# A change to a kernel

A Trainium2 kernel in raw Bass. Each change is traced through the code before it is run; then its result is given, and at the end why.

## The inputs

From the reference program:

~~~python
D_MODEL = 1024
BATCH = 1
SEQ = 256
DEPTH = 2
HEAD_DIM = 64
ROPE_THETA = 10000.0
NORM_EPS = 1e-6
Q_BLOCK = 128
D_FF = 2816
A_HEADS = 4
IDX_HEADS = 4
IDX_DIM = 64
DSA_TOPK_MAX = 256
B_HEADS = 4
MOBA_BLOCK = 256
MOBA_TOPK = 3
C_HEADS = 8
C_GROUPS = 2
C_REP = C_HEADS // C_GROUPS
CMP_BLOCK = 32
CMP_STRIDE = 16
CMP_HIDDEN = 128
SLC_BLOCK = 64
SLC_TOPN = 16
WINDOW = 512
FORCE_SCORE = 1e30
N_BRANCH = 3
A_WIDTH = A_HEADS * HEAD_DIM
B_WIDTH = B_HEADS * HEAD_DIM
C_WIDTH = C_HEADS * HEAD_DIM
IN_SIZES = (A_WIDTH, 2 * HEAD_DIM, IDX_HEADS * IDX_DIM, IDX_DIM, IDX_HEADS, 3 * B_WIDTH, C_WIDTH, 6 * C_GROUPS * HEAD_DIM, 3 * C_HEADS, N_BRANCH * D_MODEL)
IN_COLS = sum(IN_SIZES)
kernel_name = 'hybrid_dsa_moba_nsa_macaron'
_drawn_inputs = setup_inputs
def setup_inputs(seed: int = 0) -> dict:
    key = jax.random.key(seed)
    k = jax.random.split(key, 22)
    L, D = DEPTH, D_MODEL
    def nrm(kk, shape, fan_in):
        return jax.random.normal(kk, shape, jnp.float32) * (fan_in ** -0.5)
    def gain(kk, shape):
        return 1.0 + 0.05 * jax.random.normal(kk, shape, jnp.float32)
    cmp_in = CMP_BLOCK * HEAD_DIM
    return {
        'x': jax.random.normal(k[0], (BATCH, SEQ, D), jnp.float32),
        'ffn1_norm': gain(k[1], (L, D)),
        'ffn1_w_gate': nrm(k[2], (L, D, D_FF), D),
        'ffn1_w_up': nrm(k[3], (L, D, D_FF), D),
        'ffn1_w_down': nrm(k[4], (L, D_FF, D), D_FF),
        'mix_norm': gain(k[5], (L, D)),
        'w_in': nrm(k[6], (L, D, IN_COLS), D),
        'cmp_pos_k': 0.1 * jax.random.normal(k[7], (L, CMP_BLOCK, HEAD_DIM), jnp.float32),
        'cmp_w1_k': nrm(k[8], (L, cmp_in, CMP_HIDDEN), cmp_in),
        'cmp_w2_k': nrm(k[9], (L, CMP_HIDDEN, HEAD_DIM), CMP_HIDDEN),
        'cmp_pos_v': 0.1 * jax.random.normal(k[10], (L, CMP_BLOCK, HEAD_DIM), jnp.float32),
        'cmp_w1_v': nrm(k[11], (L, cmp_in, CMP_HIDDEN), cmp_in),
        'cmp_w2_v': nrm(k[12], (L, CMP_HIDDEN, HEAD_DIM), CMP_HIDDEN),
        'w_branch_a': nrm(k[13], (L, A_WIDTH, D), A_WIDTH),
        'w_branch_b': nrm(k[14], (L, B_WIDTH, D), B_WIDTH),
        'w_branch_c': nrm(k[15], (L, C_WIDTH, D), C_WIDTH),
        'w_out': nrm(k[16], (L, D, D), D),
        'ffn2_norm': gain(k[17], (L, D)),
        'ffn2_w_gate': nrm(k[18], (L, D, D_FF), D),
        'ffn2_w_up': nrm(k[19], (L, D, D_FF), D),
        'ffn2_w_down': nrm(k[20], (L, D_FF, D), D_FF),
        'final_norm': gain(k[21], (D,)),
    }
def setup_inputs(seed=0):
    import zlib
    import numpy as np
    out = dict(_drawn_inputs(seed))
    spreads = {}
    factors = {'cmp_pos_k': 8.0}
    for name, (base, spread) in spreads.items():
        noise = np.random.default_rng([zlib.crc32(name.encode()), seed]).standard_normal(out[name].shape)
        drawn = base * np.exp(spread * noise) if base else spread * noise
        out[name] = jnp.asarray(drawn.astype(out[name].dtype))
    for name, factor in factors.items():
        out[name] = (out[name] * factor).astype(out[name].dtype)
    return out
~~~

## The kernel

This version passes the check below. Parts that the changes do not touch are left out, as marked.

~~~python
from contextlib import ExitStack
import numpy as np
import concourse.bass as bass
from concourse import mybir
F32 = mybir.dt.float32
F32R = mybir.dt.float32r
BF16 = mybir.dt.bfloat16
ALU = mybir.AluOpType
ACT = mybir.ActivationFunctionType
AX_X = mybir.AxisListType.X
ds = bass.ds
P = 128
SEQ, D, DFF, DEPTH = 256, 1024, 2816, 2
NT = SEQ // P
KD = D // P
HD = 64
# ... lines 17 to 30 left out
SLAB = 2048
FSTEP = 256
NSTEP = DFF // FSTEP
FFN_SLABS = 3 * NSTEP
MIX_SLABS = 33
LAYER_SLABS = 2 * FFN_SLABS + MIX_SLABS
# ... lines 37 to 40 left out
NQB, NKB, NRB = 10, 8, 16
# ... lines 42 to 54 left out
SCORE_ORDER = [(1, 0), (0, 1), (3, 0), (2, 1), (1, 1), (0, 0), (3, 1), (2, 0)]
PAIRS = ["I", "C", "B", "S0", "W0", "S1", "W1", "A"]
ENDS = ["B", "W0", "W1", "A"]
SLOTS = [0, 1, 2, 3, 4, 5, 6, None, 7, None]
def pair_at(e):
    return SLOTS[e] if 0 <= e < len(SLOTS) else None
FIRST = [(0, 0, 1), (0, 1, 1), (0, 2, 1), (0, 3, 1), (1, 0, 1), (1, 1, 1), (1, 2, 2), (2, 0, 2), (2, 2, 2)]
PIECE = {p[:2]: n for n, p in enumerate([p for p in FIRST if p[1] + p[2] < 4])}
LAST_PIECE = {p[0]: p[1] for p in FIRST}
HEAD_COLS = {0: (0, 1), 2: (2, 3), 4: (4, 5), 5: (6, 7)}
X_PARTS = ((0, 256), (256, 256), (512, 512))
LAST_ORDER = [0, 2, 1, 3]
V_STEPS = 246
SETUP_WARM, SETUP_G = 1, 19
def build(nc, x_in, ffn1_w_gate, ffn1_w_up, ffn1_w_down, w_in, cmp_w1_k, cmp_w2_k, cmp_w1_v, cmp_w2_v,
          w_branch_a, w_branch_b, w_branch_c, w_out, ffn2_w_gate, ffn2_w_up, ffn2_w_down, final_norm,
          rows_dram, cos_t, sin_t, out):
    ctx = ExitStack()
    with ctx:
        def sb(name, shape, dt=F32):
            return ctx.enter_context(nc.sbuf_tensor(name, shape, dt))
        def sem(name):
            return ctx.enter_context(nc.semaphore(name))
        raw = sb("raw", [P, 3, SLAB])
        whi = sb("whi", [P, 3, SLAB], F32R)
        wlo = sb("wlo", [P, 3, SLAB], F32R)
        x = sb("x", [P, NT, D])
        ht_hi = sb("ht_hi", [P, KD, SEQ], F32R)
        ht_lo = sb("ht_lo", [P, KD, SEQ], F32R)
        at_hi = sb("at_hi", [P, 2, SEQ], F32R)
        at_lo = sb("at_lo", [P, 2, SEQ], F32R)
# ... lines 86 to 91 stand in the diff
        gate = gr[:, :].rearrange("p (t b c) -> p t b c", t=NT, b=3)
        rs = gr[:, 0:NT * NRB * P].rearrange("p (t b c) -> p t b c", t=NT, b=NRB)
        cmpm = gr[:, NT * NRB * P:NT * NRB * P + 1024].rearrange("p (v j c) -> p v j c", v=2, j=16)
        q_t = sb("q_t", [P, NQB, SEQ])
        k_t = sb("k_t", [P, NKB, SEQ])
        prob_all = sb("prob", [P, 2 * 1536])
        prob = prob_all[:, :].rearrange("p (b c) -> p b c", b=2)
        p_t = sb("p_t", [P, 3, 512])
        hid_rows = p_t[:, 2, 0:P]
        w1_k = sb("w1_k", [P, 1024])
        w1 = [[v.rearrange("p (j c) -> p j c", j=8) for v in halves] for halves in
              ((w1_k[:, :], gr[:, 512:1536]),
               (prob_all[:, 1024:2048], p_t[:, 0:2, :].rearrange("p f c -> p (f c)")))]
        pc_t = w1_k[:, 0:SEQ]
        sc_t = w1_k[:, SEQ:2 * SEQ]
        qn_t = prob[:, 1, 512:1536].rearrange("p (b c) -> p b c", b=4)
        bt_hi = sb("bt_hi", [P, 2, SEQ], F32R)
        bt_lo = sb("bt_lo", [P, 2, SEQ], F32R)
        cos_s = sb("cos_s", [P, NT, HD])
        sin_s = sb("sin_s", [P, NT, HD])
        rtmp = prob[:, 0, 0:NT * 8 * HD].rearrange("p (t h c) -> p t h c", t=NT, h=8)
        xg = gr[:, D:3 * D].rearrange("p (m c) -> p m c", m=4)
        last_ms = sb("last_ms", [P, 2 * NT])
        warm = sb("warm", [P, 1])
        ident = sb("ident", [P, P])
        ident_b = sb("ident_b", [P, P], BF16)
        fold = sb("fold", [P, 64])
        cmask = sb("cmask", [P, NT, SEQ])
        kmask_b = sb("kmask_b", [P, NT, CPAD], BF16)
        valid = sb("valid", [P, NT])
        hsel = sb("hsel", [P, 8])
# ... lines 123 to 144 left out
        v_blk = scr[:, 512:1024].rearrange("p (h c) -> p h c", h=8)
        ps = ctx.enter_context(nc.psum_tensor("ps", [P, 8, 512], F32))
        def gain(l, n, k):
            c = (n % 3 * DEPTH + l + n // 3) * KD + k
            return cols[:, c:c + 1]
        def pos_c(l, v):
            c = 3 * DEPTH * KD + (v * DEPTH + l) * 16
# ... lines 152 to 154 left out
        def w2v(l):
            return w2_all[:, l, 2, :]
        raw_in = [sem(f"raw_in{n}") for n in range(3)]
        hi_done = sem("hi_done")
        lo_done = sem("lo_done")
        slab_used = sem("slab_used")
        waited = sem("waited")
        x_in_sb = [sem(f"x_in{n}") for n in range(3)]
        ones_in = sem("ones_in")
        first_in = [sem(f"first_in{n}") for n in range(len(FIRST) - 3)]
        first_hi = sem("first_hi")
        head_ps = sem("head_ps")
        head_hi = sem("head_hi")
        first_lo = sem("first_lo")
        warmed = sem("warmed")
        rows_in = sem("rows_in")
        tables_in = sem("tables_in")
        setup_pe = sem("setup_pe")
        setup_v = sem("setup_v")
        setup_g = sem("setup_g")
        setup_w = sem("setup_w")
        w1_in = [sem(f"w1_in{v}") for v in range(2)]
        compressed_ps = sem("compressed_ps")
        x_new = sem("x_new")
        xt_ps = sem("xt_ps")
        hth = sem("hth")
        htl = sem("htl")
        ssq_done = sem("ssq_done")
        rstd_ready = sem("rstd_ready")
        sub_out = sem("sub_out")
# ... lines 185 to 190 stand in the diff
        fill_ps = sem("fill_ps")
        fill_a = sem("fill_a")
        v_step = sem("v_step")
        cg_done = sem("cg_done")
        cmp_ps = sem("cmp_ps")
        gelu_t = sem("gelu_t")
        gate_t = sem("gate_t")
        gate_ready = sem("gate_ready")
        sc_ps = sem("sc_ps")
        cscores_ps = sem("cscores_ps")
        cscores_out = sem("cscores_out")
        exp_done = sem("exp_done")
        exp_half = sem("exp_half")
        odd_done = sem("odd_done")
        pt_ps = sem("pt_ps")
        pt_a = sem("pt_a")
        o_ps = sem("o_ps")
        heads_hi = sem("heads_hi")
        ot_ps = sem("ot_ps")
        ot_h = sem("ot_h")
        y_ps = sem("y_ps")
        out_done = sem("out_done")
        last_msq = sem("last_msq")
        last_rstd = sem("last_rstd")
        xg_done = sem("xg_done")
        scaled_out = [sem(f"scaled_out{m}") for m in range(4)]
        at_step = {}
        def ends(l, f):
            return l == DEPTH - 1 and f == 1
        def first_bank(f):
# ... lines 221 to 227 left out
        def of(s):
            return s if isinstance(s, tuple) else (0, s)
# ... lines 230 to 234 left out
        def wait_used(eng, l, s):
            i, c = of(s)
            eng.wait_ge(slab_used, l * LAYER_SLABS + i * 3 + (c + 1 + 3))
# ... lines 238 to 250 left out
            if t == 0:
                return ps[:, 4, :].rearrange("p (j e c) -> p j e c", j=2, e=2)
            return ps[:, 2:4, :].rearrange("p e (j c) -> p j e c", j=2)
        def score_head(t, h):
            return score_views(t)[:, h // 2, h % 2, :]
        def prob_view(b, t):
            a, w = (0, P) if t == 0 else (512, SEQ)
            return prob[:, b, a:a + 4 * w].rearrange("p (h c) -> p h c", h=4)
        def heads_of(pair):
            if pair == "A":
                return QBLK["A"], KBLK["A"], 0, lambda h: A_V, A_Q
            if pair == "I":
                return QBLK["I"], KBLK["I"], 0, None, None
            if pair == "B":
                return QBLK["B"], KBLK["B"], 1, lambda h: B_V + h * HD, B_Q
            g = int(pair[1])
            v = C_VS if pair[0] == "S" else C_VW
            return QBLK["R"] + 2 * g, KBLK[pair[0]] + g, 0, lambda h: v + g * HD, C_Q + g * 4 * HD
        PT_FILLS = [(0, 0), (1, 0), (1, 1)]
        def fills_before(e):
            return 0 if e <= 1 else 1 + 3 * (e - 2)
        def pt_bank(e, f):
            return 6 if f == 1 else 4 if f == 2 and e >= 6 else 5
        PT_LAYER = fills_before(len(PAIRS))
        HID_T, K_OUT, V_OUT = slice(256, 320), slice(320, 352), slice(352, 416)
        def heads_bank(n):
            return 5 if n == 3 else 7
        def heads_parts(n):
            return ((at_hi, at_lo), (bt_hi, bt_lo), (ht_hi[:, 4:6, :], ht_lo[:, 4:6, :]),
                    (ht_hi[:, 6:8, :], ht_lo[:, 6:8, :]))[n]
        def products_to(e):
# ... lines 282 to 291 stand in the diff
        def fill_bank(f):
            return 4 + f % 4 if f < T1 else (4 + f - T1 - 2) if 2 <= f - T1 < 6 else 2 + (f - T1) % 2
        def copy_fill(copy, f):
            bank = fill_bank(f)
            if f >= len(FILLS):
                v = f - len(FILLS)
                for g in range(2):
                    src = ps[g * HD:(g + 1) * HD, bank, 0:SEQ]
                    copy(kvs[0:HD, v, g, :], src, 1.0)
                    copy(kvs[HD:P, v, g, 0:SEQ - 1], src[:, 1:SEQ], 1.0)
                return
            _, kind, b = FILLS[f]
            if kind == "pair":
                for g in range(2):
                    for half in range(2):
                        copy(k_t[half * HD:(half + 1) * HD, b + g, :], ps[g * HD:(g + 1) * HD, bank, 0:SEQ], 1.0)
                return
            into = qn_t if kind == "n" else k_t if kind == "k" else q_t
            copy(into[:, b:b + 2, :].rearrange("p b c -> p (b c)"), ps[:, bank, :], ATT_SCALE if kind in ("n", "qs") else 1.0)
        def load_x(eng, n):
            c0, w = X_PARTS[n]
            eng.dma_start(x[:, :, c0:c0 + w], x_in[:, :, c0:c0 + w].rearrange("a (t p) d -> p (a t) d", p=P))\
                .then_inc(x_in_sb[n], 16)
        def load_piece(eng, p, parts=(0, 1)):
            s, r0, nk = p
            v = raw[:, s, piece_cols(p)].rearrange("p (k c) -> p k c", k=nk)
            row, col = 512 * (s % 2) + r0 * P, FSTEP * (s // 2)
            done = first_in[PIECE[p[:2]]] if p[:2] in PIECE else raw_in[s]
            for j in parts:
                part = (ffn1_w_gate, ffn1_w_up)[j][ds(0, 1), ds(row, nk * P), ds(col, FSTEP)].rearrange("a (k p) c -> p (a k) c", p=P)
                eng.dma_start(v[:, :, j * FSTEP:(j + 1) * FSTEP], part).then_inc(done, 16)
# ... lines 323 to 333 left out
        def _(dve):
# ... lines 335 to 342 left out
            def convert(l, s, w=SLAB):
                wait_raw(dve, l, s)
                wait_hi(dve, l, s)
                i, c = of(s)
                wait_used(dve, l, (i, c - 3))
                n = slot(s)
                nc.vector.tensor_tensor(wlo[:, n, 0:w], raw[:, n, 0:w], whi[:, n, 0:w].bitcast(F32),
                                        ALU.subtract).then_inc(lo_done, 1)
            def convert_piece(p):
# ... lines 352 to 358 left out
                nc.vector.tensor_tensor(wlo[:, s, c], raw[:, s, c], whi[:, s, c].bitcast(F32), ALU.subtract)\
                    .then_inc(first_lo if p[:2] in PIECE else lo_done, 1)
            def prep(l, n, banks, blocks=range(4), cols_of=None):
                for k in cols_of or [2 * b + j for b in blocks for j in range(2)]:
                    if l == n == k == 0:
                        dve.wait_ge(head_hi, 1)
                    elif head_block(l, n, k // 2):
                        dve.wait_ge(hth, k + 1)
                    elif k % 2 == 0:
                        dve.wait_ge(hth, (l * 3 + n) * KD + k + 2)
                    src = turned_x(l, n, k, banks)
                    nc.vector.scalar_tensor_tensor(ht_lo[:, k, :], src, gain(l, n, k),
                                                   ht_hi[:, k, :].bitcast(F32), ALU.mult,
                                                   ALU.subtract).then_inc(htl, 1)
            def residual(l, n, bank0, factor, last_slab, banks=None):
                for g in range(4):
                    if g == 2 and banks:
                        convert(l, last_slab + 2)
                        prep(l, n + 1, banks, [0])
                    half, t = g // 2, g % 2
                    if g < 3:
                        dve.wait_ge(sub_out, (l * 3 + n) * 3 + g + 1)
                    else:
                        wait_used(dve, l, last_slab)
                    xv = x[:, t, half * 512:(half + 1) * 512]
                    nc.vector.scalar_tensor_tensor(xv, ps[:, bank0 + g, :], factor, xv, ALU.mult,
                                                   ALU.add).then_inc(x_new, 1)
                if banks:
                    prep(l, n + 1, banks, [1])
            def products(l, f, i):
# ... lines 389 to 403 stand in the diff
                    dve.wait_ge(head_ps, 1)
                    dve.wait_ge(setup_v, 1)
                    nc.vector.tensor_scalar(ht_hi[:, 0, :], turned_x(0, 0, 0, (2, 3)), gain(0, 0, 0), None, ALU.mult)\
                        .then_inc(head_hi, 1)
                    prep(l, n, (2, 3), cols_of=(0,))
                    for m, p in enumerate(FIRST):
                        convert_piece(p)
                        if m < 4:
                            if m != 1:
                                prep(l, n, (2, 3), cols_of=(m or 1,))
                        elif m < 6:
                            prep(l, n, (2, 3), [m - 2])
                    dve.wait_ge(setup_g, SETUP_G)
# ... lines 417 to 441 stand in the diff
                    dve.wait_ge(tables_in, TABLE_DMAS * 16)
                dve.wait_ge(proj_done, l * 12 + 2 * u + 2)
                for c0, nh, b0, part in ROPE[u]:
                    src = pr[:, :, c0:c0 + nh * HD].rearrange("p t (h c) -> p t h c", h=nh)
                    if nh == 1:
                        dst = rs[:, :, b0:b0 + 1, part * HD:part * HD + HD]
                    else:
                        dst = rs[:, :, b0:b0 + nh // 2, :].rearrange("p t b (e c) -> p t (b e) c", e=2)
                    tmp = rtmp[:, :, 0:nh, :]
                    cb = cos_s[:, :, :].unsqueeze(2).broadcast_to([P, NT, nh, HD])
                    sb_ = sin_s[:, :, :].unsqueeze(2).broadcast_to([P, NT, nh, HD])
                    own(l)
                    step(nc.vector.tensor_tensor(dst, src, cb, ALU.mult))
                    step(nc.vector.tensor_tensor(tmp[:, :, :, 0:32], src[:, :, :, 32:64], sb_[:, :, :, 0:32],
                                                 ALU.mult))
                    step(nc.vector.tensor_tensor(tmp[:, :, :, 32:64], src[:, :, :, 0:32], sb_[:, :, :, 32:64],
                                                 ALU.mult))
                    own(l)
                    step(nc.vector.tensor_tensor(dst, dst, tmp, ALU.add))
                at_step["rope", u] = count[0]
            def fill_out(l, f):
                dve.wait_ge(fill_ps, l * NFILL + f + 1)
                copy_fill(lambda o, i, k: step(nc.vector.tensor_scalar(o, i, k, None, ALU.mult)), f)
                at_step["fill", f] = count[0]
            def cmp_windows(l):
                dve.wait_ge(fill_a, l * 7 + 7)
                own(l)
                for v in range(2):
                    for g in range(2):
                        for a in range(2):
# ... lines 472 to 496 left out
            def compressed_out(l):
                dve.wait_ge(cmp_ps, l * 3 + 3)
                src = ps[:, 7, K_OUT].rearrange("p (g c) -> p g c", g=2)
                step(nc.vector.tensor_copy(kc_t[0:64, :, 0, :], src[0:64]))
                step(nc.vector.tensor_copy(kc_t[64:P, :, 1, :], src[64:P]), ("kc",))
# ... lines 502 to 527 left out
            def scaled(l, e, t):
                pair, b = PAIRS[e], e % 2
                own(l)
                if pair == "C":
                    dve.wait_ge(exp_done, l * 2 + 2)
                    src = prob[:, b, 0:256].rearrange("p (h c) -> p h c", h=16)
                    step(nc.vector.tensor_reduce(den[:, b, :], src, AX_X, ALU.add))
# ... lines 535 to 540 left out
                    step(nc.vector.tensor_tensor(src, src, rden[:, b, :].unsqueeze(2).broadcast_to([P, 16, CPAD]),
# ... lines 542 to 565 left out
            def heads_rest(l, n):
                dve.wait_ge(heads_hi, l * 4 + n + 1)
                hi, lo = (v[:, :, :].rearrange("p j c -> p (j c)") for v in heads_parts(n))
                step(nc.vector.tensor_tensor(lo, ps[:, heads_bank(n), :], hi.bitcast(F32), ALU.subtract), ("heads", n))
# ... lines 570 to 592 left out
            def gated(l, br, g):
# ... lines 594 to 602 left out
                else:
                    wait_used(dve, l, FFN_SLABS + (M_A, M_B, M_C + half)[br])
# ... lines 605 to 611 left out
            def turned_rest(l, n):
                k, bank = 2 * n, 4 + n
                dve.wait_ge(ot_h, l * 4 + n + 1)
                step(nc.vector.tensor_tensor(ht_lo[:, k:k + 2, :].rearrange("p k c -> p (k c)"), ps[:, bank, :],
                                             ht_hi[:, k:k + 2, :].rearrange("p k c -> p (k c)").bitcast(F32),
                                             ALU.subtract), ("turned", n))
            def mixer(l):
                S = FFN_SLABS
# ... lines 620 to 622 left out
                for m in range(2, 14):
                    convert(l, S + m, last_width.get(S + m, SLAB))
# ... lines 625 to 629 left out
                convert(l, S + 14)
# ... lines 631 to 638 left out
                convert(l, S + 15)
                hidden_rows(l)
                convert(l, S + 16)
# ... lines 642 to 644 left out
                convert(l, S + 17)
                rounds = [0, 0, 1, 1, 1, 1, 1, 3, 0, 0]
                done = 0
                for e in range(len(SLOTS)):
# ... lines 649 to 658 left out
                    if e > 0 and not late:
                        convert(l, S + 17 + e)
# ... lines 661 to 667 left out
                    if late:
                        convert(l, S + 17 + e)
# ... lines 670 to 672 left out
                convert(l, S + 27)
                for g in range(4):
                    gated(l, 1, g)
                convert(l, S + 28)
                gated(l, 0, 0)
                gated(l, 0, 1)
                convert(l, S + 29)
# ... lines 680 to 687 left out
                convert(l, S + 30)
                convert(l, S + 31)
                for n in range(2, 4):
                    turned_rest(l, n)
                for m in range(32, 34):
                    convert(l, S + m)
# ... lines 694 to 700 left out
            nc.vector.memset(scr[:, 0:256], float(np.uint32(0x3F803F80).view(np.float32))).then_inc(ones_in, 1)
# ... lines 702 to 809 left out
        def _(eng):
            eng.dma_start(rows[:, :], rows_dram).then_inc(rows_in, 16)
            load_piece(eng, FIRST[0], (1,))
            def convert(l, s, w=SLAB):
                wait_raw(eng, l, s)
                i, c = of(s)
                wait_used(eng, l, (i, c - 3))
                n = slot(s)
                nc.scalar.activation(whi[:, n, 0:w], raw[:, n, 0:w], ACT.Copy).then_inc(hi_done, 1)
            def convert_piece(p):
                s, c = p[0], piece_cols(p)
                if p[:2] in PIECE:
                    eng.wait_ge(first_in[PIECE[p[:2]]], 32)
                else:
                    wait_raw(eng, 0, s)
                nc.scalar.activation(whi[:, s, c], raw[:, s, c], ACT.Copy)\
                    .then_inc(first_hi if p[:2] in PIECE else hi_done, 1)
            def squares(p):
                for t in range(NT):
                    nc.scalar.activation(p_t[:, t, :].bitcast(BF16), x[:, t, :], ACT.Square,
                                         accum_out=ssq[:, t:t + 1]).then_inc(ssq_done, 1)
            def prep(l, n, banks, blocks=range(4), cols_of=None):
                for k in cols_of or [2 * b + j for b in blocks for j in range(2)]:
                    if l == n == k == 0:
                        eng.sem_inc(hth, 1)
                        continue
                    if head_block(l, n, k // 2) and k % 2 == 0:
                        eng.wait_ge(head_ps, k // 2 + 1)
                    else:
                        eng.wait_ge(xt_ps, (l * 3 + n) * 4 + k // 2 + 1)
                    src = turned_x(l, n, k, banks)
                    nc.scalar.activation(ht_hi[:, k, :], src, ACT.Copy,
                                         scale=gain(l, n, k)).then_inc(hth, 1)
                if 3 in blocks and cols_of is None:
                    squares(l * 3 + n)
            def silu(l, f, i, first):
                r, s0 = l * 2 + f, f * (FFN_SLABS + MIX_SLABS)
# ... lines 847 to 858 stand in the diff
                    for m, p in enumerate(FIRST):
                        convert_piece(p)
                        if m == 0:
                            eng.wait_ge(setup_v, 1)
                        if m in HEAD_COLS:
                            prep(l, n, (2, 3), cols_of=HEAD_COLS[m])
                        if m == 6:
                            squares(0)
                else:
                    prep(l, n, (2, 3) if f == 0 else (4, 5))
# ... lines 869 to 889 stand in the diff
                w = 512 if u < 5 else LASTU
                wait_used(eng, l, FFN_SLABS + (2 * u + 1 if u < 5 else 12))
                for t in range(NT):
                    nc.scalar.activation(pr[:, t, u * 512:u * 512 + w], ps[:, 2 * (u % 2) + t, 0:w], ACT.Copy,
                                         scale=rstd[:, t:t + 1]).then_inc(proj_done, 1)
            def gates(l, w):
                wait_used(eng, l, FFN_SLABS + 14 + 2 * w)
                for t in range(NT):
                    nc.scalar.activation(gate[:, t, w // 2, (w % 2) * 512:(w % 2 + 1) * 512], ps[:, t, :], ACT.Tanh,
                                         scale=hrstd[:, t:t + 1]).then_inc(gate_t, 1)
            def exps(l, e, before=None):
                pair, b = PAIRS[e], e % 2
                if pair == "I":
                    eng.wait_ge(sc_ps, l * len(PAIRS) + e + 1)
                    for t in range(NT):
                        o = prob_view(b, t).rearrange("p (j e) c -> p j e c", e=2)
                        ins = nc.scalar.activation(o, score_views(t), ACT.Relu, scale=IDX_SCALE)
                    ins.then_inc(exp_done, 1)
                    return
                wait_step(eng, l, ("max", e, 0))
                if pair == "C":
                    pv = prob[:, b, 0:256]
                    nc.scalar.activation(pv, pv, ACT.Exp).then_inc(exp_done, 1)
                    return
                if e == 2:
                    wait_step(eng, l, ("index", 1))
                for t in range(NT):
                    if t == 1:
                        wait_step(eng, l, ("max", e, 1))
                        if before is not None and before >= 2:
                            prob_out(l, before, 1)
# ... lines 921 to 927 left out
            def prob_out(l, e, f):
                eng.wait_ge(pt_ps, l * PT_LAYER + fills_before(e) + f + 1)
                if PAIRS[e] == "C":
                    nc.scalar.activation(pc_t, ps[:, pt_bank(e, f), 0:SEQ], ACT.Copy).then_inc(pt_a, 1)
# ... lines 932 to 934 left out
                nc.scalar.activation(p_t[:, f, :], ps[:, pt_bank(e, f), :], ACT.Copy).then_inc(pt_a, 1)
            def heads_out(l, n):
                eng.wait_ge(o_ps, l * 6 + products_to(PAIRS.index(ENDS[n])))
                if n >= 2:
                    wait_used(eng, l, FFN_SLABS + 24)
                hi = heads_parts(n)[0]
                nc.scalar.activation(hi[:, :, :].rearrange("p j c -> p (j c)"), ps[:, heads_bank(n), :],
                                     ACT.Copy).then_inc(heads_hi, 1)
            def turned(l, n):
                k, bank = 2 * n, 4 + n
                eng.wait_ge(ot_ps, l * 4 + n + 1)
                nc.scalar.activation(ht_hi[:, k:k + 2, :].rearrange("p k c -> p (k c)"), ps[:, bank, :],
                                     ACT.Copy).then_inc(ot_h, 1)
            def mixer(l):
                S = FFN_SLABS
                prep(l, 1, (2, 3))
                last_width = {S + m: nk * LASTU for m, _, nk in M_LAST}
                for m in range(2, 14):
                    convert(l, S + m, last_width.get(S + m, SLAB))
# ... lines 954 to 958 left out
                for f in range(0, NFILL, 2):
                    if f == T1 + 1:
                        convert(l, S + 14)
# ... lines 962 to 965 left out
                    copy_fill(lambda o, i, k: copied.append(nc.scalar.activation(o, i, ACT.Copy, scale=k)), f)
                    copied.pop().then_inc(fill_a, 1)
                    copied.clear()
                convert(l, S + 15)
                convert(l, S + 16)
# ... lines 971 to 974 left out
                convert(l, S + 17)
                warm_up(ACT.Exp)
                for e in range(len(SLOTS)):
# ... lines 978 to 984 left out
                    if k == 1:
                        eng.wait_ge(cscores_ps, l + 1)
                        nc.scalar.activation(sc_t, ps[:, 4, 0:SEQ], ACT.Copy).then_inc(cscores_out, 1)
                    if e > 0:
                        convert(l, S + 17 + e)
# ... lines 990 to 999 left out
                for m in range(27, 31):
                    convert(l, S + m)
                for n in range(2):
                    turned(l, n)
                convert(l, S + 31)
                for n in range(2, 4):
                    turned(l, n)
                for m in range(32, 35):
                    convert(l, S + m)
# ... lines 1009 to 1024 left out
            for m in (1, 2):
# ... lines 1026 to 1028 left out
                nc.scalar.activation(xg[:, m, :], xg[:, m, :], ACT.Copy, scale=rstd[:, t:t + 1])\
# ... lines 1030 to 1033 left out
        def _(pe):
# ... lines 1035 to 1041 left out
            def prep(l, n, banks, blocks=range(4)):
                for b in blocks:
# ... lines 1044 to 1047 left out
                    if b >= 2:
                        pe.wait_ge(htl, (l * 3 + n) * KD + 2 * (b - 1))
# ... lines 1050 to 1056 left out
            def by_pieces(l, s, kk, k, first, banks, wh, wl, start, stop):
# ... lines 1058 to 1068 left out
                kinds = [(ht_hi, wh), (ht_hi, wl), (ht_lo, wh)]
# ... lines 1070 to 1080 left out
            def wide(l, s, k0, nk, banks, width, kstart, kstop, first=False, n=0, between={}, pieces=False):
# ... lines 1082 to 1085 left out
                for kk in range(nk):
# ... lines 1087 to 1092 left out
                    if first:
                        pe.wait_ge(htl, (l * 3 + n) * KD + k + 1)
                    for t in range(NT):
                        ins = three(ps[:, banks[t], 0:width], ht_hi[:, k, t * P:(t + 1) * P],
                                    ht_lo[:, k, t * P:(t + 1) * P], wv[:, kk, :], wr[:, kk, :],
                                    k == kstart, k == kstop)
                ins.then_inc(slab_used, 1)
            def tall(l, s, hi, lo, k0, bank0, start, stop, signal=None, between={}, bank_of=lambda g: g,
# ... lines 1101 to 1104 left out
                for g in order:
# ... lines 1106 to 1108 left out
                    for j in range(2):
                        ins = three(ps[:, bank0 + bank_of(g), :], hi[:, k0 + j, t * P:(t + 1) * P],
                                    lo[:, k0 + j, t * P:(t + 1) * P], wv[:, j, half * 512:(half + 1) * 512],
# ... lines 1112 to 1116 left out
            def gate_up(l, f, i, first=False, between={}):
                r, s0 = l * 2 + f, f * (FFN_SLABS + MIX_SLABS)
                if not first:
                    pe.wait_ge(act_done, r * (2 * NSTEP) + i * 2)
                for a in range(2):
                    s = s0 + a if first else s0 + 3 * i - 1 + a if isinstance(i, int) else (i, s0 - 1 + a)
                    b = first_bank(f) if first else 0
                    head = l == f == 0 and first
                    wide(l, s, 4 * a, 4, (b, b + 1), 512, 0, KD - 1, first, 2 * f,
                         between if a == 0 else {}, head)
            def turn(l, f, i):
                r = l * 2 + f
                pe.wait_ge(act_done, r * (2 * NSTEP) + i * 2 + 2)
                for j in range(2):
                    for t in range(NT):
                        ins = nc.tensor.transpose(ps[:, 2, j * SEQ + t * P:j * SEQ + (t + 1) * P],
                                                  act[:, t, j * P:(j + 1) * P], ident[:, :])
                ins.then_inc(at_ps, 1)
            def down(l, f, i, s, start=False, between={}, order=range(4)):
                pe.wait_ge(atl, (l * 2 + f) * NSTEP + i + 1)
                if isinstance(i, int) and i == NSTEP - 1:
                    tall(l, s, ht_hi, ht_lo, KD - 2, 4, False, True, sub_out, between, order=order)
                else:
                    tall(l, s, at_hi, at_lo, 0, 4, start, False, None, between)
            def ffn(l, f):
                s0, last = f * (FFN_SLABS + MIX_SLABS), NSTEP - 1
                banks = (2, 3) if f == 0 else (4, 5)
                if f == l == 0:
                    prep(l, 0, banks, [0])
                    idle_matmuls(2)
                    gate_up(l, f, 0, True, {1: lambda: prep(0, 0, banks, [1]), 3: lambda: prep(0, 0, banks, [2, 3])})
# ... lines 1148 to 1161 stand in the diff
                    n = 2 * f + 1
                    down(l, f, last, s0 + FFN_SLABS - 1, between={3: lambda: prep(l, n, (2, 3), [0])})
                    prep(l, n, (2, 3), [1])
                else:
                    down(l, f, last, s0 + FFN_SLABS - 1, order=LAST_ORDER)
            def fill(l, f):
                bank = fill_bank(f)
                last = next((g for g in range(f - 1, -1, -1) if fill_bank(g) == bank), None)
                if last is not None:
                    if last % 2:
                        wait_step(pe, l, ("fill", last))
                    else:
                        pe.wait_ge(fill_a, l * 7 + last // 2 + 1)
                for j in range(len(FILLS[f][0]) if f < len(FILLS) else 1):
                    for t in range(NT):
                        cols_out = slice(j * SEQ + t * P, j * SEQ + (t + 1) * P)
                        if f < len(FILLS):
                            b = FILLS[f][0][j]
                            src = rs[:, t, b, :] if b < NRB else \
                                pr[:, t, C_Q + (b - NRB) * P:C_Q + (b - NRB + 1) * P]
                        else:
                            c0 = C_KC if f == len(FILLS) else C_VC
                            src = pr[:, t, c0:c0 + P]
                        ins = nc.tensor.transpose(ps[:, bank, cols_out], src, ident[:, :])
                ins.then_inc(fill_ps, 1)
            def compress(l):
                for v in range(2):
                    pe.wait_ge(w1_in[v], (l + 1) * 32)
                for j in range(8):
                    for half in range(2):
# ... lines 1192 to 1269 left out
            def branch_c(l, half, between=None):
                s = FFN_SLABS + M_C + half
# ... lines 1272 to 1274 left out
                for t in range(NT):
# ... lines 1276 to 1280 left out
                    for k in range(4):
                        hi, lo = (bt_hi[:, k, tc], bt_lo[:, k, tc]) if k < 2 else (ht_hi[:, 2 + k, tc], ht_lo[:, 2 + k, tc])
                        ins = three(ps[:, g, :], hi, lo, wv[:, k, :], wr[:, k, :], k == 0, k == 3)
# ... lines 1284 to 1293 left out
            def mixer(l):
                S = FFN_SLABS
                for u in range(5):
# ... lines 1297 to 1299 left out
                    for a in range(2):
                        wide(l, S + 2 * u + a, 4 * a, 4, banks, 512, 0, KD - 1, u == 0, 1,
                             {2: lambda: prep(l, 1, (2, 3), [2, 3])} if u == a == 0 else {})
                pe.wait_ge(proj_done, l * 12 + 8)
                for m, k0, nk in M_LAST:
                    wide(l, S + m, k0, nk, (2, 3), LASTU, 0, KD - 1)
# ... lines 1306 to 1310 left out
                wide(l, S + 13, 0, 4, (0, 1), 512, 0, KD - 1)
# ... lines 1312 to 1315 left out
                wide(l, S + 14, 4, 4, (0, 1), 512, 0, KD - 1)
# ... lines 1317 to 1329 left out
                for e in range(len(SLOTS)):
# ... lines 1331 to 1346 left out
                    wide(l, S + 15 + e, 4 * (e % 2), 4, (0, 1), 512, 0, KD - 1, between=between)
# ... lines 1348 to 1350 left out
                tall(l, S + M_B, at_hi, at_lo, 0, 0, True, True, y_ps,
                     {2: lambda: pe.wait_ge(gate_t, l * 12 + 12)}, bank_of=y_bank)
                wait_step(pe, l, ("heads", 3))
                tall(l, S + M_A, ht_hi, ht_lo, 6, 4, True, True, y_ps)
                branch_c(l, 0)
                branch_c(l, 1, lambda: turn_z(l, 0, 1))
                for a in range(4):
# ... lines 1358 to 1360 left out
                    if a == 0:
                        tall(l, S + 29, ht_hi, ht_lo, 0, 0, True, False, None,
                             {2: lambda: wait_step(pe, l, ("gated", 2, 2)),
                              3: lambda: wait_step(pe, l, ("gated", 2, 3))})
                    elif a < 3:
                        tall(l, S + 29 + a, ht_hi, ht_lo, 2 * a, 0, False, False)
                    else:
                        tall(l, S + 32, ht_hi, ht_lo, 6, 0, False, True, sub_out,
                             {3: lambda: prep(l, 2, (4, 5), [0])})
                prep(l, 2, (4, 5), [1])
            def idle_matmuls(n):
                z = scr[:, 0:256].bitcast(BF16)
# ... lines 1373 to 1385 left out
        def _(sp):
            def load(l, s, parts):
# ... lines 1388 to 1390 left out
                for dst, src in parts:
                    sp.dma_start(dst, src).then_inc(raw_in[slot(s)], 16)
# ... lines 1393 to 1412 left out
            def ffn(l, f, wg, wu, wd):
                s0 = f * (FFN_SLABS + MIX_SLABS)
                i0 = 1
                if l == f == 0:
                    load_first()
                    load_gate_up(l, s0 + 3, wg, wu, 1, FSTEP)
                    load_halves(l, s0 + 4, wd, 0, 2, 0, D)
                    i0 = 2
                else:
                    for a in range(2):
                        load_gate_up(l, s0 + a, wg, wu, a, 0)
                with sp.Fori(i0, NSTEP) as i:
                    for a in range(2):
                        load_gate_up(l, (i, s0 - 1 + a), wg, wu, a, i * FSTEP)
                    load_halves(l, (i, s0 + 1), wd, i * FSTEP - FSTEP, 2, 0, D)
                if l == f == 0:
                    for dst, src in table_loads():
                        sp.dma_start(dst, src).then_inc(tables_in, 16)
                load_halves(l, s0 + FFN_SLABS - 1, wd, DFF - FSTEP, 2, 0, D)
                if ends(l, f):
# ... lines 1433 to 1435 left out
            def mixer(l):
                S = FFN_SLABS
# ... lines 1438 to 1440 left out
                sp.wait_ge(slab_used, l * LAYER_SLABS + FFN_SLABS + 3)
# ... lines 1442 to 1490 left out
~~~

## The check

Each version is built for the chip and then run in the instruction-level simulator with its race detector on. The run must end, and the outputs must be finite and agree with the reference within bounds. A version can fail by a data race, a semaphore race, a deadlock, NaN or inf, wrong values, a read of memory that it has not written, or a refusal by the build. The simulator fills memory that was never written with NaN and refuses most reads of bytes that still belong to an earlier tile.

## Change 1, to the kernel above

~~~diff
--- before.py
+++ after.py
@@ -86,6 +86,7 @@
         scr = sb("scr", [P, 4 * SEQ])
         sg = scr[:, 0:512].rearrange("p (t c) -> p t c", t=NT)
         act = scr[:, 512:1024].rearrange("p (t c) -> p t c", t=NT)
+        act_t = scr[:, 0:512].rearrange("p (j c) -> p j c", j=2)
         kvs = scr[:, :].rearrange("p (v g c) -> p v g c", v=2, g=2)
         pr = sb("proj", [P, NT, NPROJ])
         gr = sb("gates", [P, NT * 3 * D])
@@ -185,6 +186,7 @@
         silu_done = sem("silu_done")
         act_done = sem("act_done")
         at_ps = sem("at_ps")
+        act_turned = sem("act_turned")
         ath = sem("ath")
         atl = sem("atl")
         proj_done = sem("proj_done")
@@ -282,10 +284,20 @@
             return e - 1
         def y_bank(g):
             return (g + 2) % 4
+        def by_pe(l, f, i):
+            return isinstance(i, int) and (i == NSTEP - 1 or l == f == i == 0)
+        def wait_turned(eng, l, f, i):
+            r = l * 2 + f
+            if by_pe(l, f, i):
+                eng.wait_ge(at_ps, r + 2 if i else 1)
+            else:
+                eng.wait_ge(act_turned, r * (NSTEP - 1) + i + (0 if r == 0 else -1) + 1)
+        def turned_product(l, f, i):
+            return ps[:, 2, :].rearrange("p (j c) -> p j c", j=2) if by_pe(l, f, i) else act_t
         def act_parts(i):
             if isinstance(i, int) and i == NSTEP - 1:
-                return [h[:, KD - 2:KD, :].rearrange("p j c -> p (j c)") for h in (ht_hi, ht_lo)]
-            return [h[:, :, :].rearrange("p j c -> p (j c)") for h in (at_hi, at_lo)]
+                return [h[:, KD - 2:KD, :] for h in (ht_hi, ht_lo)]
+            return [h[:, :, :] for h in (at_hi, at_lo)]
         PT_ACT = 1 + 3 * (len(PAIRS) - 2)
         def acts_before(e):
             return 0 if e <= 1 else 1 + 3 * (e - 2)
@@ -389,15 +401,21 @@
                 r = l * 2 + f
                 for t in range(NT):
                     dve.wait_ge(silu_done, r * (2 * NSTEP) + i * 2 + t + 1)
-                    if not (isinstance(i, int) and i == 0):
-                        dve.wait_ge(at_ps, r * NSTEP + i)
                     bank = t + (first_bank(f) if isinstance(i, int) and i == 0 else 0)
                     nc.vector.scalar_tensor_tensor(act[:, t, :], ps[:, bank, FSTEP:2 * FSTEP], rstd[:, t:t + 1],
                                                    sg[:, t, :], ALU.mult, ALU.mult).then_inc(act_done, 1)
+            def turn_product(l, f, i):
+                dve.wait_ge(act_done, (l * 2 + f) * (2 * NSTEP) + i * 2 + 2)
+                src = act.rearrange("p t (j c) -> p t j c", j=2)
+                dst = act_t.rearrange("p j (t c) -> p t j c", t=NT)
+                for a in range(0, P, 32):
+                    for q in range(0, P, 32):
+                        ins = nc.vector.transpose(dst[q:q + 32, :, :, a:a + 32], src[a:a + 32, :, :, q:q + 32])
+                ins.then_inc(act_turned, 1)
             def act_rest(l, f, i):
                 dve.wait_ge(ath, (l * 2 + f) * NSTEP + i + 1)
                 hi, lo = act_parts(i)
-                nc.vector.tensor_tensor(lo, ps[:, 2, :], hi.bitcast(F32), ALU.subtract).then_inc(atl, 1)
+                nc.vector.tensor_tensor(lo, turned_product(l, f, i), hi.bitcast(F32), ALU.subtract).then_inc(atl, 1)
             def ffn(l, f):
                 n, s0 = 2 * f, f * (FFN_SLABS + MIX_SLABS)
                 if f == l == 0:
@@ -417,25 +435,29 @@
                 else:
                     prep(l, n, (2, 3) if f == 0 else (4, 5), [2, 3])
                     convert(l, s0 + 2)
+                if not l == f == 0:
+                    convert(l, s0 + 3)
                 dve.wait_ge(rstd_ready, (l * 3 + n) * 3 + 3)
                 products(l, f, 0)
-                convert(l, s0 + 3)
+                if l == f == 0:
+                    convert(l, s0 + 3)
+                else:
+                    turn_product(l, f, 0)
+                convert(l, s0 + 4)
                 act_rest(l, f, 0)
-                def one(i, end=False):
-                    r, c = (0, 3 * i) if isinstance(i, int) else (i, 0)
-                    convert(l, (r, s0 + c + 1))
-                    convert(l, (r, s0 + c + 2))
+                last = NSTEP - 1
+                with dve.Fori(1, last) as i:
+                    convert(l, (i, s0 + 2))
                     products(l, f, i)
-                    if isinstance(i, int):
-                        act_rest(l, f, i)
-                    if not end:
-                        convert(l, (r, s0 + c + 3))
-                    if not isinstance(i, int):
-                        act_rest(l, f, i)
-                with dve.Fori(1, NSTEP - 1) as i:
-                    one(i)
-                one(NSTEP - 1, ends(l, f))
+                    turn_product(l, f, i)
+                    convert(l, (i, s0 + 3))
+                    convert(l, (i, s0 + 4))
+                    act_rest(l, f, i)
+                convert(l, s0 + 3 * last + 2)
+                products(l, f, last)
+                act_rest(l, f, last)
                 if not ends(l, f):
+                    convert(l, s0 + 3 * last + 3)
                     residual(l, n, 4, 0.5, s0 + FFN_SLABS - 1, (2, 3))
             def rope(l, u):
                 if u == 0:
@@ -847,12 +869,14 @@
                 wait_used(eng, l, s0 + 1 if first else s0 + 3 * i if isinstance(i, int) else (i, s0))
                 for t in range(NT):
                     if not first:
-                        eng.wait_ge(act_done, r * (2 * NSTEP) + i * 2 + t - 1)
+                        eng.wait_ge(atl, r * NSTEP + i)
                     nc.scalar.activation(sg[:, t, :], ps[:, t + (first_bank(f) if first else 0), 0:FSTEP], ACT.Silu,
                                          scale=rstd[:, t:t + 1]).then_inc(silu_done, 1)
             def act_round(l, f, i):
-                eng.wait_ge(at_ps, (l * 2 + f) * NSTEP + i + 1)
-                nc.scalar.activation(act_parts(i)[0], ps[:, 2, :], ACT.Copy).then_inc(ath, 1)
+                wait_turned(eng, l, f, i)
+                if not isinstance(i, int):
+                    wait_used(eng, l, (i, f * (FFN_SLABS + MIX_SLABS) + 1))
+                nc.scalar.activation(act_parts(i)[0], turned_product(l, f, i), ACT.Copy).then_inc(ath, 1)
             def ffn(l, f):
                 n, s0 = 2 * f, f * (FFN_SLABS + MIX_SLABS)
                 if f == l == 0:
@@ -869,21 +893,26 @@
                     convert(l, s0 + 2)
                 if f == 1:
                     warm_up(ACT.Silu)
+                if not l == f == 0:
+                    convert(l, s0 + 3)
                 eng.wait_ge(rstd_ready, (l * 3 + n) * 3 + 3)
                 silu(l, f, 0, True)
-                convert(l, s0 + 3)
+                if l == f == 0:
+                    convert(l, s0 + 3)
+                convert(l, s0 + 4)
                 act_round(l, f, 0)
-                def one(i, end=False):
-                    r, c = (0, 3 * i) if isinstance(i, int) else (i, 0)
-                    convert(l, (r, s0 + c + 1))
-                    convert(l, (r, s0 + c + 2))
+                last = NSTEP - 1
+                with eng.Fori(1, last) as i:
+                    convert(l, (i, s0 + 2))
                     silu(l, f, i, False)
-                    if not end:
-                        convert(l, (r, s0 + c + 3))
+                    convert(l, (i, s0 + 3))
+                    convert(l, (i, s0 + 4))
                     act_round(l, f, i)
-                with eng.Fori(1, NSTEP - 1) as i:
-                    one(i)
-                one(NSTEP - 1, ends(l, f))
+                convert(l, s0 + 3 * last + 2)
+                silu(l, f, last, False)
+                if not ends(l, f):
+                    convert(l, s0 + 3 * last + 3)
+                act_round(l, f, last)
                 if not ends(l, f):
                     convert(l, s0 + FFN_SLABS + 1)
             def project_out(l, u):
@@ -1148,14 +1177,13 @@
                 else:
                     gate_up(l, f, 0, True, {2: lambda: prep(l, 2 * f, banks, [2, 3])})
                 wide(l, s0 + 2, 0, 4, (0, 1), 512, 0, KD - 1, pieces=l == f == 0)
-                turn(l, f, 0)
+                if by_pe(l, f, 0):
+                    turn(l, f, 0)
                 wide(l, s0 + 3, 4, 4, (0, 1), 512, 0, KD - 1)
                 down(l, f, 0, s0 + 4, start=True)
-                turn(l, f, 1)
                 with pe.Fori(2, last) as i:
                     gate_up(l, f, i)
                     down(l, f, i - 1, (i, s0 + 1))
-                    turn(l, f, i)
                 gate_up(l, f, last)
                 down(l, f, last - 1, s0 + 3 * last + 1, between={2: lambda: turn(l, f, last)})
                 if not ends(l, f):
~~~

### Trace

1. The hunks, in order.
- h1: new view `act_t = scr[:, 0:512]` as [P,2,256], on the same bytes as `sg`.
- h2: new semaphore `act_turned`.
- h3: `by_pe`, `wait_turned`, `turned_product`; `act_parts` becomes 3-D.
- h4: `products` drops its `at_ps` wait; new `turn_product` (16 DVE transposes, one increment); `act_rest` reads `turned_product`.
- h5: the DVE `ffn` order is rewritten, with a `Fori(1, last)` and the last trip peeled.
- h6: `silu` waits on `atl` instead of `act_done`; `act_round` waits through `wait_turned` and on `slab_used`.
- h7: the ACT `ffn` is reordered to match.
- h8: PE turns only for `by_pe`; `turn(l, f, 1)` and the loop turn are gone.

2. h1, overlap of `act_t` with `sg`. Can the transpose overwrite `sg` while `products` still reads it? `turn_product` begins with `dve.wait_ge(act_done, (l * 2 + f) * (2 * NSTEP) + i * 2 + 2)`. That is met only once both `products` instructions of trip i have completed, so their reads are over and `act` is written. In the other direction, `silu(i)` writes `sg` over `act_t` of trip i-1. It waits `atl >= r*11 + i`, which is the completion of `act_rest(i-1)`. ACT's own read of `act_t` precedes that through `ath`. Ordered both ways.

3. h4, `act` reuse without the `at_ps` wait. For trip 1 at l=f=0 the earlier reader is PE's `turn(l, f, 0)`. Before `products(1)`, DVE ran `act_rest(0)`, which waits `ath >= 1`; ACT's `act_round(0)` waited `at_ps >= 1` first. The chain covers the PE read. In later trips the reader is `turn_product(i-1)`, and `act_rest(i-1)` waits on `ath`, which follows `act_turned` in `act_round`. Ordered, provided those waits are met with the right values; step 6 counts them.

4. The transpose shapes. `src` is [P, t=2, j=2, 128] and `dst` is [P, t=2, j=2, 128], with `dst` addressing column j*256 + t*128 + c. For a and q in 0, 32, 64, 96, each instruction moves `src[a:a+32, :, :, q:q+32]` to `dst[q:q+32, :, :, a:a+32]`. Both are [32,2,2,32], four 32x32 blocks each. Element (a+y, t, j*128+q+x) goes to (q+x, j, t*128+a+y). PE's `turn` gives the same layout. The Trainium skill's VectorE page says that the DVE transposes in 32x32 blocks within SBUF, and this loop places those blocks explicitly. Sixteen instructions cover the tile. The single increment is on the last of an in-order queue; the Trainium skill's VectorE page does describe a DRAIN after each DVE op as a start gap but not a visibility fence. ACT's readers rest on that last increment; it is a suspicion of lesser weight.

5. h6, `at_hi` reuse. `act_round(i)` in the loop waits `wait_used(eng, l, (i, s0 + 1))`, which names the slab of `down(l, f, i - 1, (i, s0 + 1))`. For i=1 that is slab s0+4, `down(0)`. `wait_used` adds 3 beyond slab+1; the SP line `sp.wait_ge(slab_used, l * LAYER_SLABS + FFN_SLABS + 3)` carries the same offset. Where `slab_used` gets its starting value is in lines left out. At i=0 the wait is absent, and earlier users are at least a sub-layer away. The last trip writes `ht_hi` blocks 6 and 7; its `silu` waits for slab 3*last, the second gate/up slab, whose reads of `ht` are then over.

6. h3, the counts. `at_ps` first: at r=0 PE turns i=0 (value 1) and i=10 (value 2); the formula gives 1, then r+2 = 2. At r=1 the last turn makes 3, and r+2 = 3. Those agree.
Now `act_turned`, one increment per `turn_product`. At r=0 DVE takes `if l == f == 0: convert(l, s0 + 3)` and skips `turn_product(l, f, 0)`, so the calls are i=1..9 and the value after trip i is i. At r>=1 the calls are i=0..9, so the value after trip i is 9 + 10(r-1) + i + 1 = 10r + i.
The wait is `r * (NSTEP - 1) + i + (0 if r == 0 else -1) + 1`. For r>=1 this is 10r + i, which matches: r=1, i=0 gives 10 against 9+1. For r=0 it is i + 1. At r=0, i=1 it asks for 2 while only 1 has been posted. At i=5 it would ask 6 against 5, and at i=9 it would ask 10 against 9. The question is whether a later increment can arrive before ACT must pass.

7. Following r=0, trip 1. ACT runs `silu(1)` after `atl >= 1`, then converts slabs s0+6 and s0+7, then reaches `act_round(1)` and stops at `act_turned >= 2`. DVE runs `products(1)`, `turn_product(1)` (value 1), the two converts, then `act_rest(1)`, which waits `ath >= 2`. That increment comes from the stopped `act_round(1)`. The second `turn_product` sits behind `act_rest(1)` in DVE's own stream, and it would also need `silu(2)`, which is behind ACT's wait. No other printed line increments `act_turned`. PE runs `gate_up(2)` as far as its slabs go, then stalls in `down(1)` on `atl >= 2`. The cycle is closed.

8. Could the loop variable start lower? `eng.Fori(1, last)` gives i=1 on its first trip, and the neighbour `silu_done ... + i * 2 + t + 1` in `products` wants 3 and 4 there, matching two per trip. So i=1 stands.

9. Does trip 0 of the first FFN get through? ACT converts s0+3 and s0+4 before `act_round(0)`. Slab 4 needs slab 1 used, which PE finishes in the first `gate_up`, before the turn. PE's `turn(0)` needs `act_done >= 2`, from `products(0)`, which precedes those converts on DVE. PE's `wide(s0+3)` needs convert 3, which needs slab 0 used. No stop there, so trip 1 is reached.

10. Other places, briefly. Operands: the `act_parts` and `turned_product` views are all [P,2,256], ACT and DVE may read PSUM bank 2, and each DVE instruction has at most one PSUM input. Removed PE turns leave `at_ps` with only the `by_pe` users, which step 6 counted. `scr` gains no bytes.

11. Weighing. The off-by-one in `wait_turned` at r=0 is certain on every schedule and is met in the second FFN step of the first layer. The transposes with a single increment are only a possible concern, and no output is reached. The forecast is a hang, with ACT on `act_turned` and DVE on `ath`.

Verdict before the run: it deadlocks (chance of passing: 3 in 100).

### Result

The version deadlocked.

~~~text
DeadlockException: Deadlock detected!
simulate(): machine quiescent with 6 timeline(s) still parked — deadlock:
  Core 0: DVE waits for ACT, ACT waits for DVE.
  The program has branches, so an instruction said to be still to come may never run.
  Core 0: DVE is stuck at I-177 (TensorTensor, kernel.py:418): ath (Sem142) is 1 and must be >= 2. ACT I-2119 (Activation, kernel.py:879) would add 1, but comes 1 instruction after I-2118, where ACT is stuck; 10 more instructions would add to it.
  Core 0: ACT is stuck at I-2118 (EventSemaphore, just before kernel.py:879): act_turned (Sem141) is 1 and must be >= 2. DVE I-159 (StreamTranspose, kernel.py:413) adds 1 on each pass of its loop, and DVE is stuck in that loop at I-177; 6 more instructions would add to it.
  Core 0: SP is stuck at I-7562 (FusedRegOps, just before kernel.py:1420): lo_done (Sem104) is 11 and must be >= 12. DVE I-132 (TensorTensor, kernel.py:361) adds 1 on each pass of its loop, and DVE is stuck in that loop at I-177; 96 more instructions would add to it.
  Core 0: PL is stuck at I-1912 (EventSemaphore, just before kernel.py:811): ssq_done (Sem135) is 2 and must be >= 4. ACT I-2154 (Activation, kernel.py:851) would add 1, but comes 22 instructions after I-2118, where ACT is stuck; 13 more instructions would add to it.
  Core 0: PE is stuck at I-3330 (RegisterAlu, just before kernel.py:1065): atl (Sem143) is 1 and must be >= 2. DVE I-177 (TensorTensor, kernel.py:418) would add 1, but DVE is stuck at it; 10 more instructions would add to it.
~~~

## Trying a fix

Steps 6 and 7 already found this fault. ACT at I-2118 asks `act_turned` for 2 where one `turn_product` has posted 1; DVE at I-177 therefore sees `ath` 1, not 2, and PE sees `atl` 1. The SP and PL waits follow from these.

~~~diff
--- before.py
+++ after.py
@@ -292,5 +292,5 @@
                 eng.wait_ge(at_ps, r + 2 if i else 1)
             else:
-                eng.wait_ge(act_turned, r * (NSTEP - 1) + i + (0 if r == 0 else -1) + 1)
+                eng.wait_ge(act_turned, r * (NSTEP - 1) + i)
         def turned_product(l, f, i):
             return ps[:, 2, :].rearrange("p (j c) -> p j c", j=2) if by_pe(l, f, i) else act_t
~~~

The first FFN posts 1 to 9 for trips 1 to 9, and each later one posts 10r + i for trips 0 to 9, so the new wait asks for exactly those counts. Slab order and the reuse of `act_t`, `act` and `at_hi` also close when recounted. What remains is a fault hidden past trip 1, such as a race over the sixteen transposes with one increment or over the removed `at_ps` waits; neither looks likely. Chance of passing: 88 in 100.

The patched version passed the check.

The pass confirms the count `r * (NSTEP - 1) + i` and shows no second fault behind trip 1 in the simulator; the patched version was not run on a chip. The patch cures the fault. It gives up no overlap and no part of the change, and the `at_ps` counts in `wait_turned` need no mending. The race detector reported nothing on the sixteen transposes or the dropped `at_ps` waits.

## Why change 1 failed

The deciding rule, from the code, is that a `wait_ge` must not ask for more than can be posted before it. Before the change PE turned every trip, with one `at_ps` increment each, so the wait for `r * NSTEP + i + 1` needed no special case for the first FFN. A chip would hang too: the Trainium skill's page on debugging hangs lists unsatisfiable semaphore waits as a cause (not run).

The trace in hindsight. The forecast of a hang was right. Steps 6 and 7 decided it, and they hold: step 6 compared posts with requests, and step 7 closed the cycle between ACT and DVE.

Step 5 left the starting value of `slab_used` open, since its lines are left out. The recount of slab order in the try rests on those same left-out lines; only the run bears it out. Step 4's doubt over sixteen transposes with one increment applies unchanged to the patched version; the simulator's pass there does not settle it for a chip. Neither doubt caused this result.

To carry over. When a change moves some trips of a loop to another engine and counts them on a new semaphore, tabulate posts against waits separately for each sub-layer whose set of moved trips differs. Here that is the first one, where a skipped trip shifts the count by one.
